# A change to a kernel

A Trainium2 kernel in raw Bass. Each change is traced through the code before it is run; then its result is given, and at the end why.

## The inputs

From the reference program:

~~~python
D_MODEL = 1024
BATCH = 1
SEQ = 256
DEPTH = 2
EPS = 1e-6
PLE_DIM = 256
N_BRANCHES = 4
CONV_CH = 512
CONV_K = 31
SSM_HEADS = 8
SSM_HEAD_DIM = 64
SSM_INNER = SSM_HEADS * SSM_HEAD_DIM
SSM_GROUPS = 2
SSM_STATE = 64
SSM_CONV = 5
SSM_CONV_CH = SSM_INNER + 2 * SSM_GROUPS * SSM_STATE
SSM_CHUNK = 128
ATT_PATTERNS = ((128, 1), (512, 4), (2048, 16))
ATT_GROUPS = len(ATT_PATTERNS)
ATT_HEADS = 8
ATT_HEAD_DIM = 64
ATT_WIDTH = ATT_HEADS * ATT_HEAD_DIM
REL_BUCKETS = 32
REL_MAX_DIST = 1024
FNET_GROUPS = 4
FNET_GROUP_DIM = 128
FNET_WIDTH = FNET_GROUPS * FNET_GROUP_DIM
FFN_DIM = 2816
N_EXPERTS = 8
TOP_K = 2
EXPERT_DIM = 3584
ATT_IN_COLS = 3 * ATT_GROUPS * ATT_WIDTH
CONV_IN_COLS = 2 * CONV_CH
SSM_IN_COLS = SSM_INNER + SSM_CONV_CH + 2 * SSM_HEADS
FNET_IN_COLS = FNET_WIDTH
OFF_CONV = ATT_IN_COLS
OFF_SSM = OFF_CONV + CONV_IN_COLS
OFF_FNET = OFF_SSM + SSM_IN_COLS
IN_COLS = OFF_FNET + FNET_IN_COLS
kernel_name = 'hybrid_parallel_mixer_encoder'
~~~

The reference program's inputs, by name, type and shape:

~~~text
x: float32 [1, 256, 1024]
p: float32 [2, 1, 256, 256]
rel_bias: float32 [32, 24]
norm_mix: float32 [2, 1024]
w_in: float32 [2, 1024, 7440]
conv_dw: float32 [2, 31, 512]
conv_dw_b: float32 [2, 512]
conv_ln_g: float32 [2, 512]
conv_ln_b: float32 [2, 512]
conv_out: float32 [2, 512, 1024]
ssm_conv_w: float32 [2, 5, 768]
ssm_conv_b: float32 [2, 768]
ssm_a_log: float32 [2, 2, 8]
ssm_dt_bias: float32 [2, 2, 8]
ssm_d: float32 [2, 8]
ssm_norm: float32 [2, 512]
ssm_out: float32 [2, 512, 1024]
attn_out: float32 [2, 512, 1024]
fnet_out: float32 [2, 512, 1024]
w_gate: float32 [2, 4, 1024, 1024]
b_gate: float32 [2, 4, 1024]
w_out: float32 [2, 1024, 1024]
norm_ffn: float32 [2, 1024]
ffn_w1: float32 [1, 1024, 2816]
ffn_w3: float32 [1, 1024, 2816]
ffn_w2: float32 [1, 2816, 1024]
moe_router: float32 [1, 1024, 8]
moe_w1: float32 [1, 8, 1024, 3584]
moe_w3: float32 [1, 8, 1024, 3584]
moe_w2: float32 [1, 8, 3584, 1024]
ple_gate: float32 [2, 1024, 1024]
ple_proj: float32 [2, 256, 1024]
final_norm: float32 [1024]
~~~

## The kernel

This version passes the check below. Parts that the changes do not touch are left out, as marked.

~~~python
from contextlib import ExitStack
import math
import numpy as np
import concourse.bass as bass
from concourse import mybir
F32 = mybir.dt.float32
F32R = mybir.dt.float32r
I32 = mybir.dt.int32
U32 = mybir.dt.uint32
ACT = mybir.ActivationFunctionType
ALU = mybir.AluOpType
AX_X = mybir.AxisListType.X
P = 128
D_MODEL = 1024
SEQ = 256
DEPTH = 2
EPS = 1e-6
PLE_DIM = 256
N_BRANCHES = 4
CONV_CH, CONV_K = 512, 31
SSM_HEADS, SSM_HEAD_DIM, SSM_GROUPS, SSM_STATE, SSM_CONV = 8, 64, 2, 64, 5
# ... lines 22 to 24 left out
ATT_GROUPS, ATT_HEADS, ATT_HEAD_DIM = 3, 8, 64
ATT_WIDTH = ATT_HEADS * ATT_HEAD_DIM
REL_BUCKETS, REL_MAX_DIST = 32, 1024
FNET_GROUPS, FNET_GROUP_DIM = 4, 128
FNET_WIDTH = FNET_GROUPS * FNET_GROUP_DIM
FFN_DIM, N_EXPERTS, EXPERT_DIM = 2816, 8, 3584
# ... lines 31 to 35 left out
KT = D_MODEL // P
TT = SEQ // P
CT = CONV_CH // P
XT = SSM_CONV_CH // P
# ... lines 40 to 43 left out
BLK = 2048
RING = 6
COLS = BLK // KT
PROJ_BLOCKS = 29
BRANCH_BLOCKS = 6
MIX_BLOCKS = PROJ_BLOCKS + N_BRANCHES * BRANCH_BLOCKS + 4
MIX_ROUNDS = 10
DENSE_CHUNKS = FFN_DIM // COLS
EXP_CHUNKS = EXPERT_DIM // COLS
# ... lines 53 to 58 stand in the diff
DENSE_UNITS, PASS_UNITS = 6 * DENSE_CHUNKS, 6 * EXP_CHUNKS
DENSE_BLOCKS = 3 * DENSE_CHUNKS
FIRST_BLOCKS = 4
FIRST_UNITS = 4
MAX_PASSES = 2 * N_EXPERTS
# ... lines 64 to 86 left out
N_PROJ = 59
# ... lines 88 to 93 left out
HB = N_BRANCHES // 2
LATE_BLOCKS = HB * BRANCH_BLOCKS + 4
EARLY_BLOCKS = 17
BRANCH_UNITS, LATE_UNITS = 2 * BRANCH_BLOCKS, 2 * LATE_BLOCKS
# ... lines 98 to 101 left out
def trunk_program(nc, x, wm, wd, we, wp, pk_in, cst_in, onehot, relb, out):
    ctx = ExitStack()
    with ctx:
        def sb(name, shape, dt=F32):
            return ctx.enter_context(nc.sbuf_tensor(name, shape, dt))
        def sem(name):
            return ctx.enter_context(nc.semaphore(name))
        scratch = nc.dram_tensor("bias_rows", [ATT_HEADS, ATT_GROUPS, 2 * SEQ], F32)
        with nc.sbuf_tensor("ring", [P, RING, BLK], F32) as ring:
# ... lines 111 to 113 left out
        xn = sb("xn", [P, KT, SEQ])
        mix = sb("mix", [P, KT, SEQ])
        pk = sb("params_sb", [P, PK])
        cst = sb("constants_sb", [P, CK])
        gs = sb("gs", [P, 2, SEQ])
        gt = sb("gt", [P, 2, SEQ])
# ... lines 120 to 122 left out
        cnt = sb("cnt", [P, 4])
        passes_sb = sb("passes", [P, 1], I32)
# ... lines 125 to 128 left out
        def msb(name, shape, dt=F32):
            return mixers.enter_context(nc.sbuf_tensor(name, shape, dt))
# ... lines 131 to 169 left out
        xhi = sb("xhi", [P, KT, SEQ], F32R)
        whi = sb("whi", [P, SLOTS, UNIT], F32R)
        wlo = sb("wlo", [P, SLOTS, UNIT], F32R)
        xlo = sb("xlo", [P, KT, SEQ], F32R)
        hhi = sb("hhi", [P, 2, 2, SEQ], F32R)
        hlo = sb("hlo", [P, 2, 2, SEQ], F32R)
        hs, hid = gs, gt
        yx = sb("yx", [P, D_MODEL])
        gat = sb("gat", [P, TT, P])
        gatw = sb("gatw", [P, TT, P])
        sca = sb("sca", [P, SEQ])
# ... lines 181 to 190 left out
        onehot_sb = ybr_flat[0:REL_BUCKETS + 1, 0:n_oh].rearrange("p (g c) -> p g c", g=ATT_GROUPS)
        relb_sb = ybr_flat[0:REL_BUCKETS + 1, n_oh:n_oh + ATT_GROUPS * ATT_HEADS]
        rows_sb = ybr_flat[0:ATT_HEADS, 2048:2048 + n_oh].rearrange("p (g c) -> p g c", g=ATT_GROUPS)
        ps = ctx.enter_context(nc.psum_tensor("ps", [P, 8 * 512], F32))
        def bank(b, lo=0, n=512):
            return ps[:, 512 * b + lo:512 * b + lo + n]
        def par(name, i=0, n=1):
            return pk[:, AT[name] + i:AT[name] + i + n]
        def con(name, i=0, n=P):
            return cst[:, CAT[name] + i:CAT[name] + i + n]
        s_loaded = [sem(f"ring_loaded{i}") for i in range(RING)]
# ... lines 202 to 204 left out
        s_relT = sem("bias_rows_product")
        s_relL = sem("bias_inputs_loaded")
        s_relC = sem("bias_rows_copied")
        s_relW = sem("bias_rows_written")
        s_pk = sem("params_loaded")
        s_h = sem("h_with_ffn")
        s_hr = sem("h_tile_ready")
        s_sq = sem("squares_ready")
# ... lines 213 to 216 left out
        s_xn = sem("xn_ready")
        s_pj = sem("proj_tile_ready")
# ... lines 219 to 266 left out
        s_wo = sem("w_out_tile_ready")
        s_th = sem("late_unit_hi")
        s_tl = sem("late_unit_lo")
        s_eh = sem("early_unit_hi")
        s_ed = sem("early_unit_lo")
        s_eih = sem("early_input_hi")
        s_eil = sem("early_input_lo")
# ... lines 274 to 279 left out
        s_wh = sem("weight_unit_hi")
        s_wl = sem("weight_unit_lo")
        s_wu = sem("weight_unit_used")
# ... lines 283 to 299 left out
        s_st = sem("scatter_transposed")
# ... lines 301 to 306 stand in the diff
        s_out = sem("out_written")
        s_step = sem("pool_step")
        def wait_block(eng, r, j):
            eng.wait_ge(s_loaded[j % RING], (r + (j // RING + 1)) * 16)
        def load_block(eng, j, src, used=None):
# ... lines 312 to 318 left out
        def mixer_used(l, j):
            if j < PROJ_BLOCKS:
                return s_pj, l * N_PROJ + (2 * j + 2 + (1 if j >= 9 else 0))
            if j < MIX_BLOCKS - LATE_BLOCKS:
                b, k = divmod(j - PROJ_BLOCKS, BRANCH_BLOCKS)
                return s_br, l * (N_BRANCHES * KT) + (b * KT + (2, 4, 4, 6, 8, 8)[k])
            return s_tl, l * LATE_UNITS + 2 * (j - (MIX_BLOCKS - LATE_BLOCKS) + 1)
# ... lines 326 to 332 stand in the diff
            return 2 * j + 2 + (1 if j >= 9 else 0)
        def tile_w(j, half):
            return [ring[:, j % RING, k * COLS + half * P:k * COLS + half * P + P] for k in range(KT)]
        block = ctx.enter_context(nc.Block())
        @block.sync
        def _(sp):
# ... lines 339 to 341 left out
            sp.dma_start(pk[:, :], pk_in[0]).then_inc(s_pk, 16)
            def load_ple(l, used):
                for j in range(PLE_BLOCKS):
# ... lines 345 to 363 stand in the diff
                        for j in range(RING):
                            load_block(sp, j, wd[i * RING + j], split_used(i * RING + j))
                    for j in range(3):
                        load_block(sp, j, wd[DENSE_CHUNKS // 2 * RING + j], split_used(DENSE_BLOCKS - 3 + j))
# ... lines 368 to 374 stand in the diff
                        for j in range(FIRST_BLOCKS, FIRST_BLOCKS + RING):
                            load_block(sp, j, we[i * RING + j], split_used(i * RING + (n * RING + DENSE_BLOCKS + j)))
# ... lines 377 to 387 left out
                    with sp.If(n > N_EXPERTS):
                        with sp.Fori(0, N_EXPERTS * PASS_ROUNDS) as i:
                            load_round(i, N_EXPERTS * PASS_ROUNDS)
# ... lines 391 to 399 stand in the diff
                for k, (a, b) in enumerate(zip(lhs, rhs)):
                    m = pe.matmul(dst, a, b, start=k == 0, stop=k == len(lhs) - 1)
                return m
            def norm_sum(k, j):
                pe.wait_ge(s_sq, k * KT + (j + 1))
                m = pe.matmul(bank(7, 0, SEQ), con("ones"), mix[:, j, :], start=j == 0, stop=j == KT - 1,
                              skip_group_check=True)
                if j == KT - 1:
                    m.then_inc(s_ms, 1)
            def project(l):
                base = l * N_PROJ
                def room(t):
                    if t >= 4:
                        pe.wait_ge(s_pf, base + (t - 3))
                def weights(j, k, lo, n):
# ... lines 415 to 426 stand in the diff
                    for half in range(2):
# ... lines 428 to 430 left out
                def token_major(j, t):
                    for tt in range(TT):
                        room(t + tt)
# ... lines 434 to 444 stand in the diff
                room(t)
                pe.wait_ge(s_pk, l * 16 + 16)
# ... lines 447 to 455 left out
                for j in range(11, 17):
# ... lines 457 to 462 stand in the diff
                    wait_block(pe, l * LAYER0_ROUNDS, j)
# ... lines 464 to 615 left out
            def three(dst, lhs, rhs, first, last):
                pe.matmul(dst, lhs[0], rhs[0], start=first, stop=False, skip_group_check=True)
                pe.matmul(dst, lhs[0], rhs[1], start=False, stop=False, skip_group_check=True)
                return pe.matmul(dst, lhs[1], rhs[0], start=False, stop=last, skip_group_check=True)
            def both(hi, lo, *at):
                return hi[at], lo[at]
# ... lines 622 to 647 left out
            def mix_out(l):
                pe.wait_ge(s_bm, (l + 1) * (N_BRANCHES * KT) + 2)
                units = l * LATE_UNITS + HB * BRANCH_UNITS
                for m_ in range(KT):
                    if m_ >= 4:
                        pe.wait_ge(s_hr, l * (2 * KT) + (m_ - 3))
                    for u in range(2):
                        unit = m_ // 2 * 2 + u
                        pe.wait_ge(s_tl, units + (unit + 1))
                        for k in range(4 * u, 4 * u + 4):
# ... lines 658 to 664 stand in the diff
                        norm_sum(l * 2 + 1, m_ - 2)
                norm_sum(l * 2 + 1, KT - 2)
# ... lines 667 to 720 left out
            def experts(passes):
# ... lines 722 to 740 left out
                def scatter(n, m_):
                    pe.wait_ge(s_ea, n * KT + (m_ + 1))
                    pe.matmul(bank(6 + m_ % 2, 0, SEQ), yx[:, m_ * P:m_ * P + P], sca[:, :],
                              start=True, stop=True).then_inc(s_eo, 1)
# ... lines 745 to 801 left out
                done = pe.snap(passes, min_val=N_EXPERTS, max_val=MAX_PASSES)
# ... lines 803 to 839 stand in the diff
                ssm_prep(l)
                query_key_heads(l)
                ssm_out(l)
# ... lines 843 to 891 stand in the diff
                    early_highs(2 * pair + 4)
# ... lines 893 to 1005 left out
            def attention(l):
# ... lines 1007 to 1011 left out
                for j in range(2):
# ... lines 1013 to 1022 stand in the diff
            def late_first(l):
# ... lines 1024 to 1026 left out
            def branches(l):
                free_after = (2, 2, 4, 4, 4, 4, 6, 6, 8, 8, 8, 8)
                with act.Fori(HB, N_BRANCHES) as b:
                    done = l * (N_BRANCHES * KT) + b * KT
# ... lines 1031 to 1043 left out
                            highs_of(6 + (0, 2, 6)[m_ // 2], (2, 4, 2)[m_ // 2])
                act.wait_ge(s_br, (l + 1) * (N_BRANCHES * KT))
# ... lines 1046 to 1055 stand in the diff
                act.wait_ge(s_wu, units + (u + 1))
                lo = (first + u) % 2 * UNIT
                act.activation(whi[:, slot, :], ring[:, j % RING, lo:lo + UNIT], ACT.Copy).then_inc(s_wh, 1)
            def highs(units, first, n, r, j):
                for u in range(n):
                    high(units, first, u, r, j + (first % 2 + u) // 2)
            def dense():
# ... lines 1063 to 1069 stand in the diff
                        act.wait_ge(s_hm, c)
                    act.activation(hs[:, :, :], ps[:, 0:1024].rearrange("p (b t) -> p b t", b=2)[:, :, 0:SEQ],
# ... lines 1072 to 1093 left out
            def experts():
                act.wait_ge(s_rr, 1)
                n_p = act.value_load(passes_sb[0:1, 0:1], min_val=N_EXPERTS, max_val=MAX_PASSES)
                def tokens(n):
                    for j in range(2):
                        act.wait_ge(s_xg, n * 2 + (j + 1))
                        act.activation(xhi[:, 4 * j:4 * j + 4, 0:P], bank(6 + j).rearrange("p (c t) -> p c t", c=4),
                                       ACT.Copy).then_inc(s_xgc, 1)
                def sums(n):
# ... lines 1103 to 1111 stand in the diff
                    r = q * PASS_ROUNDS + r0
                    def chunk(k, cc, j, rr):
                        act.wait_ge(s_wu, u0 + (SLOTS if cc == 0 else k * 6 + (SLOTS - 2)))
                        act.wait_ge(s_hm, c0 + k)
                        act.activation(hs[:, 0, :], bank(cc % 2, 0, SEQ), ACT.Silu).then_inc(s_si, 1)
                        highs(u0 + (k * 6 + 4), 2, 2, rr, j)
                        if cc == EXP_CHUNKS - 2:
                            act.wait_ge(s_st, q + 1)
                            act.activation(sca[:, :], bank(6, 0, SEQ), ACT.Copy).then_inc(s_stc, 1)
                        act.wait_ge(s_ht, c0 + k + (1 - DENSE_CHUNKS))
                        act.activation(hhi[:, cc % 2, :, 0:P], bank(2 + cc % 2, 0, SEQ).rearrange(
                            "p (h t) -> p h t", h=2), ACT.Copy).then_inc(s_hh, 1)
                        if cc == 0:
                            sums(q)
                        for u in range(2, 6):
                            high(u0 + (k * 6 + 4), 2, u, rr, j + u // 2)
                    for k in range(4):
                        chunk(k, k, 4 + 3 * k, r)
                    with act.Fori(2, EXP_CHUNKS // 2 - 1) as i:
                        for c in range(2):
                            chunk(i * 2 + c, 4 + c, 4 + 3 * c, r + i)
                    k = EXP_CHUNKS - 2
                    chunk(k, k, 4 + 3 * k, r)
# ... lines 1135 to 1186 stand in the diff
                for u in range(2):
                    dve.wait_ge(s_eh, l * (2 * EARLY_BLOCKS) + (2 * j + u + 1))
                    cols = slice(u * UNIT, u * UNIT + UNIT)
                    dve.tensor_tensor(ring_lo[:, j % RING, cols], ring[:, j % RING, cols],
                                      whi[:, (2 * j + u) % SLOTS, :], ALU.subtract).then_inc(s_ed, 1)
            def glu_pair(l, pair):
                dve.wait_ge(s_pf, l * N_PROJ + (4 * pair + 4))
# ... lines 1194 to 1205 stand in the diff
                glu_pair(l, 0)
                early_low(l, 5)
                early_low(l, 6)
                glu_pair(l, 1)
            def conv(l, first, last):
                n = l * (CT * CONV_K)
                for op in range(first, last):
# ... lines 1213 to 1215 left out
                    col = par("conv_dw", op)
# ... lines 1217 to 1418 left out
            def attention(l):
                with dve.Fori(0, HB) as i:
# ... lines 1421 to 1430 stand in the diff
                    dve.wait_ge(s_ih, l * KT + (first + k + 1))
                    dve.tensor_tensor(xlo[:, 2 * k:2 * k + 2, :], src[:, 2 * k:2 * k + 2, :], xhi[:, 2 * k:2 * k + 2, :],
                                      ALU.subtract).then_inc(s_il, 1)
            def branches(l):
# ... lines 1435 to 1437 left out
                with dve.Fori(HB, N_BRANCHES) as b:
                    units = l * LATE_UNITS + b * BRANCH_UNITS + (-HB * BRANCH_UNITS)
# ... lines 1440 to 1447 left out
                    for m_ in range(0, KT, 2):
                        gated(l, b, m_, 4, 4)
                        gated(l, b, m_ + 1, 4, 4)
                        if m_ < 6:
# ... lines 1452 to 1461 stand in the diff
            def low(units, first, u, r, j):
                slot = (first + u) % SLOTS
                dve.wait_ge(s_wh, units + (u + 1))
                lo = (first + u) % 2 * UNIT
                dve.tensor_tensor(wlo[:, slot, :], ring[:, j % RING, lo:lo + UNIT], whi[:, slot, :],
                                  ALU.subtract).then_inc(s_wl, 1)
            def lows(units, first, n, j):
# ... lines 1469 to 1479 stand in the diff
                        dve.wait_ge(s_hl, c)
# ... lines 1481 to 1493 left out
                        chunk(i * 2 + (c + 1), (c + 1) % 2, 6, i * 12 + (14 + 6 * c), 7 + 3 * c)
# ... lines 1495 to 1504 stand in the diff
                    nonlocal done
# ... lines 1506 to 1518 left out
                        link(dve.tensor_scalar(oh[:, tt, c, :], con("experts", 0, N_EXPERTS), topf[:, tt, c:c + 1], None,
                                               ALU.is_equal))
# ... lines 1521 to 1547 left out
            def experts():
# ... lines 1549 to 1562 left out
                def add(n, m_):
                    dve.wait_ge(s_eo, n * KT + (m_ + 1))
                    if m_ == 0:
# ... lines 1566 to 1573 stand in the diff
                    def chunk(k, cc, j):
# ... lines 1575 to 1595 left out
                    chunk(k, k, 4 + 3 * k)
# ... lines 1597 to 1623 stand in the diff
                conv(l, 8, 16)
# ... lines 1625 to 1638 left out
                ssm_out(l)
# ... lines 1640 to 1653 stand in the diff
                pad = PAD if t is glu else SPAD
# ... lines 1655 to 1659 left out
            def load_bias(l, i, slot):
                for tt in range(TT):
                    src = bass.AP(tensor=scratch.ap().tensor,
                                  offset=(i * 2 + slot) * (ATT_GROUPS * 2 * SEQ) + tt * P,
# ... lines 1664 to 1670 stand in the diff
                pool.wait_ge(s_pj, l * N_PROJ + T_Q)
                pool.sem_inc(s_step, 1)
                with pool.Fori(0, SSM_HEADS // SSM_GROUPS) as hh:
                    pool.wait_ge(s_dtc, l * DTC + DTC)
                    n = l * SSM_HEADS + hh * 2
                    for g in range(SSM_GROUPS):
                        pool.wait_ge(s_r, n + (g + 1))
                        for d in range(2):
                            for tt in range(TT):
                                col = dta[:, tt, bass.ds(hh + (d * SSM_HEADS + g * 4), 1)]
# ... lines 1681 to 1738 left out
    norm = 1.0 / math.sqrt(SEQ * FNET_GROUP_DIM)
# ... lines 1740 to 1742 left out
             "before": t[:, None] < t[None], "ones": np.ones((P, P)), "slots": np.tile(t, (P, 1)),
# ... lines 1744 to 1749 left out
        half, hb = window // (2 * dil), REL_BUCKETS // 2
# ... lines 1751 to 1808 left out
~~~

## The check

Each version is built for the chip and then run in the instruction-level simulator with its race detector on. The run must end, and the outputs must be finite and agree with the reference within bounds. A version can fail by a data race, a semaphore race, a deadlock, NaN or inf, wrong values, a read of memory that it has not written, or a refusal by the build. The simulator fills memory that was never written with NaN and refuses most reads of bytes that still belong to an earlier tile.

## Change 1, to the kernel above

~~~diff
--- before.py
+++ after.py
@@ -53,6 +53,9 @@
 DENSE_ROUNDS = (3 * DENSE_CHUNKS + RING - 1) // RING
 PASS_ROUNDS = 3 * EXP_CHUNKS // RING
 PLE_BLOCKS = 5
+PLE_UNITS = 2 * (PLE_BLOCKS - 1)
+PLE_SLOT = (0, 1, 2, 3, 4, 5, 2, 3)
+OUT_SLOT = (0, 1, 2, 3, 4, 5, 2, 3)
 LAYER0_ROUNDS = MIX_ROUNDS + DENSE_ROUNDS + 1
 UNIT = BLK // 2
 SLOTS = 6
@@ -301,6 +304,11 @@
         s_stc = sem("scatter_copied")
         s_eo = sem("expert_out_tile")
         s_ea = sem("expert_out_added")
+        s_pp = sem("ple_projections_ready")
+        s_uh = sem("ple_unit_hi")
+        s_ul = sem("ple_unit_lo")
+        s_phh = sem("ple_input_hi")
+        s_phl = sem("ple_input_lo")
         s_pl = sem("ple_tile_ready")
         s_pg = sem("ple_gate_ready")
         s_pt = sem("ple_term_ready")
@@ -326,7 +334,9 @@
         def split_used(block):
             return s_wl, 2 * block + (2 - 2 * RING)
         def ple_used(l, j):
-            return s_pl, l * KT + (KT + (KT if j == PLE_BLOCKS - 1 else 2 * j + 2))
+            return (s_pp, l + 1) if j == PLE_BLOCKS - 1 else (s_ul, l * PLE_UNITS + 2 * j + 2)
+        def ple_round(l):
+            return LAYER0_ROUNDS + MIX_ROUNDS + 1 if l else MIX_ROUNDS + DENSE_ROUNDS
         def xn_high(k):
             return (hhi if k < KT // 2 else hlo)[:, k % 4 // 2, k % 2, :]
         def proj_tiles(j):
@@ -345,19 +355,19 @@
                     load_block(sp, j, wp[l, j], used(j))
                 for j in range(PLE_BLOCKS, RING):
                     skip_block(sp, j, used(j))
-            with sp.Fori(0, DEPTH) as l:
+            for l in range(DEPTH):
                 for j in range(MIX_BLOCKS):
-                    if j < PLE_BLOCKS:
-                        used = ple_used(l - 1, j)
+                    if j < RING:
+                        used = ple_used(l - 1, j) if l and j < PLE_BLOCKS else None
                     else:
-                        used = mixer_used(l, j - RING) if j >= RING else None
+                        used = mixer_used(l, j - RING)
                     load_block(sp, j, wm[l, j], used)
                 for j in range(MIX_BLOCKS, MIX_ROUNDS * RING):
                     skip_block(sp, j, mixer_used(l, j - RING))
                 def first_used(j):
                     at = MIX_ROUNDS * RING - RING + j
                     return mixer_used(l, at) if at < MIX_BLOCKS else None
-                with sp.If(l < 1):
+                if l < 1:
                     for j in range(RING):
                         load_block(sp, j, wd[j], first_used(j))
                     with sp.Fori(1, DENSE_CHUNKS // 2) as i:
@@ -368,7 +378,7 @@
                     for j in range(3, RING):
                         skip_block(sp, j, split_used(DENSE_BLOCKS - 3 + j))
                     load_ple(0, lambda j: split_used(DENSE_BLOCKS + 3 + j) if j < 3 else None)
-                with sp.Else():
+                else:
                     for j in range(RING):
                         load_block(sp, j, we[j], first_used(j))
                     def load_round(i, n):
@@ -391,9 +401,10 @@
                         finish(MAX_PASSES)
                     with sp.Else():
                         finish(N_EXPERTS)
-            sp.wait_ge(s_xn, KT * (2 * DEPTH + 1))
-            sp.dma_start(out, xn[:, :, :]).then_inc(s_out, 16)
-            sp.wait_ge(s_out, 16)
+            for j in range(0, KT, 2):
+                sp.wait_ge(s_xn, KT * (2 * DEPTH) + j + 2)
+                sp.dma_start(out[:, j:j + 2, :], xn[:, j:j + 2, :]).then_inc(s_out, 16)
+            sp.wait_ge(s_out, 16 * KT // 2)
         @block.tensor
         def _(pe):
             def chain(dst, lhs, rhs):
@@ -415,12 +426,21 @@
                     at = (k % 4) * COLS + lo
                     return (whi[:, (2 * j + k // 4) % SLOTS, at:at + n],
                             ring_lo[:, j % RING, k * COLS + lo:k * COLS + lo + n])
+                def first_block():
+                    for k in range(KT):
+                        if k % 4 == 0:
+                            pe.wait_ge(s_ed, l * (2 * EARLY_BLOCKS) + (k // 4 + 1))
+                        if k % 2 == 0:
+                            pe.wait_ge(s_eil, l * 4 + (k // 2 + 1))
+                        for half in range(2):
+                            m = three(bank(half, 0, SEQ), weights(0, k, half * P, P), (xn_high(k), xlo[:, k, :]),
+                                      k == 0, k == KT - 1)
+                            if k == KT - 1:
+                                m.then_inc(s_pj, 1)
                 def product(dst, j, operands, first):
                     for k in range(KT):
                         if first and k % 4 == 0:
                             pe.wait_ge(s_ed, l * (2 * EARLY_BLOCKS) + (2 * j + k // 4 + 1))
-                        if first and j == 0 and k % 2 == 0:
-                            pe.wait_ge(s_eil, l * 4 + (k // 2 + 1))
                         m = three(dst, *operands(k), k == 0, k == KT - 1)
                     m.then_inc(s_pj, 1)
                 def feature_major(j, t):
@@ -434,11 +454,13 @@
                         sl = slice(tt * P, tt * P + P)
                         product(bank((t + tt) % 4, 0, COLS), j,
                                 lambda k: ((xn_high(k)[:, sl], xlo[:, k, sl]), weights(j, k, 0, COLS)), tt == 0)
-                pe.wait_ge(s_xn, l * (2 * KT) + KT)
-                t = 0
-                for j in range(7):
+                first_block()
+                t = 2
+                for j in range(1, 7):
                     feature_major(j, t)
                     t += 2
+                    if l == 0 and j == 3:
+                        bias_rows()
                 for j in range(7, 9):
                     token_major(j, t)
                     t += 2
@@ -457,6 +479,13 @@
                     token_major(j, t)
                     t += 2
                 assert t == T_Q
+            def bias_rows():
+                pe.wait_ge(s_relL, 32)
+                for g in range(ATT_GROUPS):
+                    m = pe.matmul(ps[0:ATT_HEADS, (4 + g) * 512:(4 + g) * 512 + 512],
+                                  relb_sb[:, g * ATT_HEADS:(g + 1) * ATT_HEADS],
+                                  onehot_sb[:, g, :], start=True, stop=True)
+                m.then_inc(s_relT, 1)
             def query_key(l, t):
                 j = 17 + t // 2
                 if t % 2 == 0:
@@ -658,7 +687,7 @@
                             if k % 2 == 0:
                                 pe.wait_ge(s_il, l * KT + (4 + k // 2 + 1))
                             col = (k % 4) * COLS + (m_ % 2) * P
-                            m = three(bank(m_ % 4, 0, SEQ), both(whi, wlo, slice(None), unit % SLOTS, slice(col, col + P)),
+                            m = three(bank(m_ % 4, 0, SEQ), both(whi, wlo, slice(None), OUT_SLOT[unit], slice(col, col + P)),
                                       both(xhi, xlo, slice(None), k), k == 0, k == KT - 1)
                     m.then_inc(s_wo, 1)
                     if m_ >= 2:
@@ -803,37 +832,46 @@
                 pe.wait_ge(s_edc, done + 1)
                 pe.wait_ge(s_stc, done + 1)
                 for m_ in range(KT):
-                    scatter(done, m_)
+                    if m_ >= 4:
+                        pe.wait_ge(s_h, KT + (m_ - 3))
+                    pe.matmul(bank(4 + m_ % 4, 0, SEQ), yx[:, m_ * P:m_ * P + P], sca[:, :],
+                              start=True, stop=True).then_inc(s_eo, 1)
             def ple(l, passes):
-                pe.wait_ge(s_h, l + 1)
-                r = l * (LAYER0_ROUNDS - DENSE_ROUNDS) + pe.snap(passes, min_val=0, max_val=MAX_PASSES) * PASS_ROUNDS \
-                    + l + (MIX_ROUNDS + DENSE_ROUNDS)
-                wait_block(pe, r, 4)
+                r = ple_round(l)
+                if l:
+                    r = pe.snap(passes, min_val=0, max_val=MAX_PASSES) * PASS_ROUNDS + r
+                wait_block(pe, r, PLE_BLOCKS - 1)
                 for m_ in range(KT):
-                    if m_ % 2 == 0:
-                        wait_block(pe, r, m_ // 2)
+                    m = chain(bank(m_ // 2, m_ % 2 * SEQ, SEQ),
+                              [ring[:, PLE_BLOCKS - 1, c * D_MODEL + m_ * P:c * D_MODEL + m_ * P + P]
+                               for c in range(PLE_DIM // P)],
+                              [par("p", c * SEQ, SEQ) for c in range(PLE_DIM // P)])
+                m.then_inc(s_pp, 1)
+                for m_ in range(KT):
+                    if m_ >= 3:
+                        pe.wait_ge(s_pg, l * KT + (m_ - 2))
+                    for k in range(KT):
+                        u = m_ // 2 * 2 + k // 4
+                        if m_ % 2 == 0 and k % 4 == 0:
+                            pe.wait_ge(s_ul, l * PLE_UNITS + (u + 1))
+                        if m_ == 0 and k % 2 == 0:
+                            pe.wait_ge(s_phl, l * 4 + (k // 2 + 1))
+                        col = (k % 4) * COLS + (m_ % 2) * P
+                        m = three(bank(4 + m_ % 3, 0, SEQ), both(whi, wlo, slice(None), PLE_SLOT[u], slice(col, col + P)),
+                                  both(xhi, xlo, slice(None), k), k == 0, k == KT - 1)
+                    m.then_inc(s_pl, 1)
                     if m_ >= 2:
-                        pe.wait_ge(s_pt, l * KT + (m_ - 1))
-                    chain(bank(2 * (m_ % 2), 0, SEQ), [ring[:, 4, c * D_MODEL + m_ * P:c * D_MODEL + m_ * P + P]
-                                                      for c in range(PLE_DIM // P)],
-                          [par("p", c * SEQ, SEQ) for c in range(PLE_DIM // P)])
-                    m = chain(bank(2 * (m_ % 2) + 1, 0, SEQ), tile_w(m_ // 2, m_ % 2), [h[:, k, :] for k in range(KT)])
-                    m.then_inc(s_pl, 1)
-            pe.sem_inc(s_pl, KT)
+                        norm_sum(l * 2 + 2, m_ - 2)
+                norm_sum(l * 2 + 2, KT - 2)
+                norm_sum(l * 2 + 2, KT - 1)
             pe.sem_inc(s_wu, SLOTS)
             pe.sem_inc(s_r, 2)
             pe.sem_inc(s_s, 1)
             passes = pe.alloc_register("passes_pe")
-            pe.wait_ge(s_relL, 32)
-            for g in range(ATT_GROUPS):
-                m = pe.matmul(ps[0:ATT_HEADS, g * 512:g * 512 + 512],
-                              relb_sb[:, g * ATT_HEADS:(g + 1) * ATT_HEADS],
-                              onehot_sb[:, g, :], start=True, stop=True)
-            m.then_inc(s_relT, 1)
             pe.wait_ge(s_cst, 16)
             for j in range(KT):
                 norm_sum(0, j)
-            with pe.Fori(0, DEPTH) as l:
+            for l in range(DEPTH):
                 project(l)
                 fnet(l)
                 x_token_major(l)
@@ -843,49 +881,62 @@
                 attention(l)
                 branches(l)
                 mix_out(l)
-                pe.reg_mov(passes, 0)
-                with pe.If(l < 1):
+                if l < 1:
                     dense()
-                with pe.Else():
+                else:
                     route()
                     experts(passes)
                 ple(l, passes)
-                for j in range(KT):
-                    norm_sum(l * 2 + 2, j)
         @block.scalar
         def _(act):
-            def squares(ready):
-                for j in range(KT):
-                    if ready is not None:
-                        act.wait_ge(s_hr, ready + (j + 1))
-                    act.activation(mix[:, j, :], h[:, j, :], ACT.Square).then_inc(s_sq, 1)
+            def square(ready, j):
+                if ready is not None:
+                    act.wait_ge(s_hr, ready + (j + 1))
+                act.activation(mix[:, j, :], h[:, j, :], ACT.Square).then_inc(s_sq, 1)
             def norm_root(k):
                 act.wait_ge(s_var, k + 1)
                 act.activation(rms_t[:, 1, :], rms_t[:, 0, :], ACT.Sqrt).then_inc(s_sd, 1)
+            def early_high(l, j):
+                if j < EARLY_BLOCKS:
+                    if j >= 3:
+                        act.wait_ge(s_pj, l * N_PROJ + proj_tiles(j - 3))
+                    elif l:
+                        act.wait_ge(s_pl, (l - 1) * KT + (2, KT, 6)[j])
+                    act.wait_ge(s_loaded[j % RING], (l * LAYER0_ROUNDS + (j // RING + 1)) * 16)
+                    for u in range(2):
+                        act.activation(whi[:, (2 * j + u) % SLOTS, :], ring[:, j % RING, u * UNIT:u * UNIT + UNIT],
+                                       ACT.Copy).then_inc(s_eh, 1)
             def project(l):
                 base = l * N_PROJ
                 def tile(t, dst, func=ACT.Copy, rows=(0, SEQ)):
                     act.wait_ge(s_pj, base + (t + 1))
                     act.activation(dst, bank(t % 4, *rows), func).then_inc(s_pf, 1)
                 def early_highs(j):
-                    if j < EARLY_BLOCKS:
-                        if j >= 3:
-                            act.wait_ge(s_pj, base + proj_tiles(j - 3))
-                        act.wait_ge(s_loaded[j % RING], (l * LAYER0_ROUNDS + (j // RING + 1)) * 16)
-                        for u in range(2):
-                            act.activation(whi[:, (2 * j + u) % SLOTS, :], ring[:, j % RING, u * UNIT:u * UNIT + UNIT],
-                                           ACT.Copy).then_inc(s_eh, 1)
-                early_highs(0)
-                early_highs(1)
-                for k in range(4):
-                    act.wait_ge(s_xn, l * (2 * KT) + (2 * k + 2))
-                    act.activation((hhi if k < 2 else hlo)[:, k % 2, :, :], xn[:, 2 * k:2 * k + 2, :],
-                                   ACT.Copy).then_inc(s_eih, 1)
+                    early_high(l, j)
+                def input_highs(first, last):
+                    for k in range(first, last):
+                        act.wait_ge(s_xn, l * (2 * KT) + (2 * k + 2))
+                        act.activation((hhi if k < 2 else hlo)[:, k % 2, :, :], xn[:, 2 * k:2 * k + 2, :],
+                                       ACT.Copy).then_inc(s_eih, 1)
+                if l == 0:
+                    early_highs(0)
+                    input_highs(0, 2)
+                    early_highs(1)
+                    input_highs(2, 4)
+                else:
+                    early_highs(1)
+                    input_highs(0, 4)
                 early_highs(2)
                 act.wait_ge(s_pk, l * 16 + 16)
                 for pair in range(2):
                     for c in range(2):
                         tile(4 * pair + c, glu_a[:, pair, c, :])
+                    if l == 0 and pair == 1:
+                        act.wait_ge(s_relT, 1)
+                        act.activation(rows_sb, ps[0:ATT_HEADS, 4 * 512:7 * 512].rearrange("p (g c) -> p g c", g=3),
+                                       ACT.Copy).then_inc(s_relC, 1)
+                        act.wait_ge(s_relC, 1)
+                        act.dma_start(scratch.ap(), rows_sb).then_inc(s_relW, 16)
                     early_highs(2 * pair + 3)
                     for c in range(2):
                         tile(4 * pair + 2 + c, glu_s[:, pair, c, :], ACT.Sigmoid)
@@ -1013,10 +1064,10 @@
                     m = act.activation(ybr[:, ATT * CT + 2 * j:ATT * CT + 2 * j + 2, ::-1],
                                        bank(j).rearrange("p (c t) -> p c t", c=2), ACT.Copy)
                 m.then_inc(s_yba, 1)
-            def late_high(u, r, j):
+            def late_high(u, r, j, slot=None):
                 act.wait_ge(s_loaded[j % RING], (r + (j // RING + 1)) * 16)
                 lo = u % 2 * UNIT
-                act.activation(whi[:, u % SLOTS, :], ring[:, j % RING, lo:lo + UNIT], ACT.Copy).then_inc(s_th, 1)
+                act.activation(whi[:, u % SLOTS if slot is None else slot, :], ring[:, j % RING, lo:lo + UNIT], ACT.Copy).then_inc(s_th, 1)
             def late_inputs(l):
                 for k in range(4):
                     act.activation(xhi[:, 2 * k:2 * k + 2, :], xn[:, 2 * k:2 * k + 2, :], ACT.Copy).then_inc(s_ih, 1)
@@ -1046,10 +1097,22 @@
                 for k in range(4):
                     act.wait_ge(s_bm, l * (N_BRANCHES * KT) + ((N_BRANCHES - 1) * KT + 2 * k + 4))
                     act.activation(xhi[:, 2 * k:2 * k + 2, :], mix[:, 2 * k:2 * k + 2, :], ACT.Copy).then_inc(s_ih, 1)
-                for u in range(2, 8):
-                    if u >= SLOTS:
-                        act.wait_ge(s_wo, l * KT + 2)
+                for u in range(2, 6):
                     late_high(u, l * LAYER0_ROUNDS + N_BRANCHES, PROJ_BLOCKS + u // 2)
+                for m_ in range(KT):
+                    if m_ == 3:
+                        act.wait_ge(s_wo, l * KT + 4)
+                        for u in range(6, 8):
+                            late_high(u, l * LAYER0_ROUNDS + N_BRANCHES, PROJ_BLOCKS + u // 2, OUT_SLOT[u])
+                    if m_ == 5:
+                        first_highs(l)
+                    square(l * (2 * KT), m_)
+            def first_highs(l):
+                act.wait_ge(s_wo, l * KT + 2)
+                if l == 0:
+                    highs(0, 0, 2, MIX_ROUNDS, 0)
+                else:
+                    highs(DENSE_UNITS, 0, 2, LAYER0_ROUNDS + MIX_ROUNDS, 0)
             def high(units, first, u, r, j):
                 slot = (first + u) % SLOTS
                 act.wait_ge(s_loaded[j % RING], (r + (j // RING + 1)) * 16)
@@ -1063,7 +1126,7 @@
                 for k in range(4):
                     act.wait_ge(s_xn, KT + 2 * k + 2)
                     act.activation(xhi[:, 2 * k:2 * k + 2, :], xn[:, 2 * k:2 * k + 2, :], ACT.Copy).then_inc(s_xh, 1)
-                highs(0, 0, 8, MIX_ROUNDS, 0)
+                highs(2, 2, 6, MIX_ROUNDS, 1)
                 def chunk(c, par_, n, units, r, j, first=False):
                     act.wait_ge(s_wu, (4 if first else c * 6 + 2) + SLOTS)
                     if not first:
@@ -1103,9 +1166,10 @@
                     act.wait_ge(s_wu, n * PASS_UNITS + (DENSE_UNITS + FIRST_UNITS + SLOTS))
                     act.activation(yx[:, :], ps[:, 4 * 512:6 * 512], ACT.Copy).then_inc(s_edc, 1)
                 r0 = LAYER0_ROUNDS + MIX_ROUNDS
+                highs(DENSE_UNITS + 2, 2, 2, r0, 1)
+                highs(DENSE_UNITS + 4, 4, 2, r0, 2)
                 tokens(0)
-                highs(DENSE_UNITS, 0, 4, r0, 0)
-                highs(DENSE_UNITS + 4, 4, 4, r0, 2)
+                highs(DENSE_UNITS + 6, 0, 2, r0, 3)
                 with act.Fori(0, n_p) as q:
                     c0 = q * EXP_CHUNKS + DENSE_CHUNKS
                     u0 = q * PASS_UNITS + (DENSE_UNITS + FIRST_UNITS)
@@ -1135,52 +1199,74 @@
                     tokens(q + 1)
                     chunk(k + 1, k + 1, 7 + 3 * k, r)
                 sums(n_p)
-            def ple(l):
+                return n_p
+            def ple(l, n_p=None):
+                r = ple_round(l)
+                if l:
+                    r = n_p * PASS_ROUNDS + r
+                def unit(u):
+                    j = u // 2
+                    if u >= SLOTS:
+                        act.wait_ge(s_pl, l * KT + 4)
+                    elif l == 0:
+                        act.wait_ge(s_wu, DENSE_UNITS + (u + 1))
+                    act.wait_ge(s_loaded[j], (r + 1) * 16)
+                    act.activation(whi[:, PLE_SLOT[u], :], ring[:, j, u % 2 * UNIT:u % 2 * UNIT + UNIT],
+                                   ACT.Copy).then_inc(s_uh, 1)
+                for u in range(4):
+                    unit(u)
+                for k in range(4):
+                    act.wait_ge(s_h, l * KT + (2 * k + 2))
+                    act.activation(xhi[:, 2 * k:2 * k + 2, :], h[:, 2 * k:2 * k + 2, :], ACT.Copy).then_inc(s_phh, 1)
+                unit(4)
+                unit(5)
                 for m_ in range(KT):
-                    act.wait_ge(s_pl, l * KT + (KT + m_ + 1))
+                    if m_ == 3:
+                        unit(6)
+                        unit(7)
+                    if m_ == 5 and l < DEPTH - 1:
+                        early_high(l + 1, 0)
+                    act.wait_ge(s_pl, l * KT + (m_ + 1))
                     if m_ >= 2:
                         act.wait_ge(s_pt, l * KT + (m_ - 1))
-                    act.activation(gs[:, m_ % 2, :], bank(2 * (m_ % 2) + 1, 0, SEQ), ACT.Tanh,
-                                   scale=0.5).then_inc(s_pg, 1)
+                    act.activation(gs[:, m_ % 2, :], bank(4 + m_ % 3, 0, SEQ), ACT.Tanh, scale=0.5).then_inc(s_pg, 1)
+                    if m_ >= 1:
+                        square(l * (2 * KT) + KT, m_ - 1)
+                square(l * (2 * KT) + KT, KT - 1)
             act.dma_start(relb_sb, relb).then_inc(s_relL, 16)
             act.wait_ge(s_x, 16)
-            squares(None)
-            act.wait_ge(s_relT, 1)
-            act.activation(rows_sb, ps[0:ATT_HEADS, 0:3 * 512].rearrange("p (g c) -> p g c", g=3),
-                           ACT.Copy).then_inc(s_relC, 1)
-            act.wait_ge(s_relC, 1)
-            act.dma_start(scratch.ap(), rows_sb).then_inc(s_relW, 16)
-            with act.Fori(0, DEPTH) as l:
+            for j in range(KT):
+                square(None, j)
+            for l in range(DEPTH):
                 norm_root(l * 2)
                 project(l)
                 fnet(l)
                 query_key_heads(l)
                 attention(l)
                 branches(l)
-                squares(l * (2 * KT))
                 norm_root(l * 2 + 1)
-                with act.If(l < 1):
+                if l < 1:
                     dense()
-                with act.Else():
+                    ple(l)
+                else:
                     route()
-                    experts()
-                ple(l)
-                squares(l * (2 * KT) + KT)
-                with act.If(l < DEPTH - 1):
+                    ple(l, experts())
+                if l < DEPTH - 1:
                     act.dma_start(pk[:, :], pk_in[DEPTH - 1]).then_inc(s_pk, 16)
             norm_root(2 * DEPTH)
         @block.vector
         def _(dve):
             def gain(k, j):
                 return cst[:, bass.ds(k * KT + (CAT["gains"] + j), 1)]
-            def norm(k):
+            def norm_scale(k):
                 dve.wait_ge(s_ms, k + 1)
                 dve.tensor_scalar(rms_t[:, 0, :], bank(7, 0, SEQ), 1.0 / D_MODEL, EPS, ALU.mult,
                                   ALU.add).then_inc(s_var, 1)
                 dve.wait_ge(s_sd, k + 1)
                 dve.reciprocal(rstd[:, :], rms_t[:, 1, :]).then_inc(s_rs, 1)
                 dve.wait_ge(s_rs, k + 1)
-                for j in range(KT):
+            def norm_out(k, first, last):
+                for j in range(first, last):
                     dve.scalar_tensor_tensor(out=xn[:, j, :], in0=h[:, j, :], scalar=gain(k, j), in1=rstd[:, :],
                                              op0=ALU.mult, op1=ALU.mult).then_inc(s_xn, 1)
             def early_low(l, j):
@@ -1194,12 +1280,20 @@
                 dve.tensor_tensor(glu[:, 2 * pair:2 * pair + 2, PAD:PAD + SEQ], glu_a[:, pair, :, :],
                                   glu_s[:, pair, :, :], ALU.mult).then_inc(s_glu, 1)
             def early(l):
-                for k in range(4):
+                def input_low(k):
                     dve.wait_ge(s_eih, l * 4 + (k + 1))
                     dve.tensor_tensor(xlo[:, 2 * k:2 * k + 2, :], xn[:, 2 * k:2 * k + 2, :],
                                       (hhi if k < 2 else hlo)[:, k % 2, :, :], ALU.subtract).then_inc(s_eil, 1)
-                    if k == 0:
-                        early_low(l, 0)
+                norm_scale(l * 2)
+                norm_out(l * 2, 0, 4)
+                if l == 0:
+                    early_low(l, 0)
+                input_low(0)
+                norm_out(l * 2, 4, 6)
+                input_low(1)
+                norm_out(l * 2, 6, 8)
+                input_low(2)
+                input_low(3)
                 for j in range(1, 5):
                     early_low(l, j)
                 dve.wait_ge(s_pk, l * 16 + 16)
@@ -1421,10 +1515,11 @@
                     dve.wait_ge(s_mz, l + 1)
                     for half in range(2):
                         pair(l, i, half)
-            def late_low(units, u, j):
+            def late_low(units, u, j, slot=None):
+                slot = u % SLOTS if slot is None else slot
                 dve.wait_ge(s_th, units + (u + 1))
                 lo = u % 2 * UNIT
-                dve.tensor_tensor(wlo[:, u % SLOTS, :], ring[:, j % RING, lo:lo + UNIT], whi[:, u % SLOTS, :],
+                dve.tensor_tensor(wlo[:, slot, :], ring[:, j % RING, lo:lo + UNIT], whi[:, slot, :],
                                   ALU.subtract).then_inc(s_tl, 1)
             def input_low(l, first, src):
                 for k in range(4):
@@ -1452,10 +1547,15 @@
                             lows_of(6 + (0, 2, 6)[m_ // 2], (2, 4, 2)[m_ // 2])
                 dve.wait_ge(s_bm, (l + 1) * (N_BRANCHES * KT) + 2)
                 input_low(l, 4, mix)
-                for u in range(2, 8):
+                for u in range(2, 6):
                     late_low(l * LATE_UNITS + HB * BRANCH_UNITS, u, PROJ_BLOCKS + u // 2)
             def mix_out(l):
                 for m_ in range(KT):
+                    if m_ == 4:
+                        for u in range(6, 8):
+                            late_low(l * LATE_UNITS + HB * BRANCH_UNITS, u, PROJ_BLOCKS + u // 2, OUT_SLOT[u])
+                    if m_ == 6:
+                        lows(l * DENSE_UNITS, 0, 2, 0)
                     dve.wait_ge(s_wo, l * KT + (m_ + 1))
                     dve.scalar_tensor_tensor(out=h[:, m_, :], in0=bank(m_ % 4, 0, SEQ), scalar=0.5, in1=h[:, m_, :],
                                              op0=ALU.mult, op1=ALU.add).then_inc(s_hr, 1)
@@ -1469,11 +1569,18 @@
                 for u in range(n):
                     low(units, first, u, 0, j + (first % 2 + u) // 2)
             def dense():
-                for k in range(4):
+                def input_low(k):
                     dve.wait_ge(s_xh, k + 1)
                     dve.tensor_tensor(xlo[:, 2 * k:2 * k + 2, :], xn[:, 2 * k:2 * k + 2, :], xhi[:, 2 * k:2 * k + 2, :],
                                       ALU.subtract).then_inc(s_xl, 1)
-                lows(0, 0, 8, 0)
+                norm_out(1, 0, 4)
+                input_low(0)
+                norm_out(1, 4, 6)
+                input_low(1)
+                norm_out(1, 6, 8)
+                input_low(2)
+                input_low(3)
+                lows(2, 2, 6, 1)
                 def chunk(c, par_, n, units, j, first=False):
                     dve.wait_ge(s_si, c + 1)
                     if not first:
@@ -1495,10 +1602,12 @@
                 c = DENSE_CHUNKS - 2
                 chunk(c, c % 2, 4, 8 + 6 * c, 4 + 3 * c)
                 chunk(c + 1, (c + 1) % 2, 0, 0, 0)
+                for u in range(4):
+                    ple_low(0, u)
                 dve.wait_ge(s_wu, DENSE_UNITS + SLOTS)
                 for m_ in range(KT):
-                    i = dve.tensor_tensor(h[:, m_, :], h[:, m_, :], bank(4 + m_ // 2, (m_ % 2) * SEQ, SEQ), ALU.add)
-                i.then_inc(s_h, 1)
+                    dve.tensor_tensor(h[:, m_, :], h[:, m_, :], bank(4 + m_ // 2, (m_ % 2) * SEQ, SEQ),
+                                      ALU.add).then_inc(s_h, 1)
             def route():
                 done = 0
                 def link(i, s=s_rc):
@@ -1566,8 +1675,10 @@
                         dve.wait_ge(s_ea, n * KT + 2)
                     dve.tensor_tensor(h[:, m_, :], h[:, m_, :], bank(6 + m_ % 2, 0, SEQ), ALU.add).then_inc(s_ea, 1)
                 one_hots(0)
+                lows(DENSE_UNITS + 2, 2, 2, 1)
+                lows(DENSE_UNITS + 4, 4, 2, 2)
                 tokens(0)
-                lows(DENSE_UNITS, 0, 8, 0)
+                lows(DENSE_UNITS + 6, 0, 2, 3)
                 with dve.Fori(0, n_p) as q:
                     c0 = q * EXP_CHUNKS + DENSE_CHUNKS
                     u0 = q * PASS_UNITS + (DENSE_UNITS + FIRST_UNITS)
@@ -1597,27 +1708,43 @@
                     tokens(q + 1)
                     chunk(k + 1, k + 1, 7 + 3 * k)
                 for m_ in range(KT):
-                    add(n_p, m_)
-                dve.memset(cnt[:, 3:4], 0.0).then_inc(s_h, 1)
+                    dve.wait_ge(s_eo, n_p * KT + (m_ + 1))
+                    dve.tensor_tensor(h[:, m_, :], h[:, m_, :], bank(4 + m_ % 4, 0, SEQ), ALU.add).then_inc(s_h, 1)
+                for u in range(4):
+                    ple_low(1, u)
+            def ple_low(l, u):
+                dve.wait_ge(s_uh, l * PLE_UNITS + (u + 1))
+                lo = u % 2 * UNIT
+                dve.tensor_tensor(wlo[:, PLE_SLOT[u], :], ring[:, u // 2, lo:lo + UNIT], whi[:, PLE_SLOT[u], :],
+                                  ALU.subtract).then_inc(s_ul, 1)
             def ple(l):
-                dve.wait_ge(s_h, l + 1)
+                for k in range(4):
+                    dve.wait_ge(s_phh, l * 4 + (k + 1))
+                    dve.tensor_tensor(xlo[:, 2 * k:2 * k + 2, :], h[:, 2 * k:2 * k + 2, :], xhi[:, 2 * k:2 * k + 2, :],
+                                      ALU.subtract).then_inc(s_phl, 1)
+                ple_low(l, 4)
+                ple_low(l, 5)
+                dve.wait_ge(s_pp, l + 1)
                 for m_ in range(KT):
+                    if m_ == 3:
+                        ple_low(l, 6)
+                        ple_low(l, 7)
+                    if m_ == 6 and l < DEPTH - 1:
+                        early_low(l + 1, 0)
                     dve.wait_ge(s_pg, l * KT + (m_ + 1))
-                    dve.scalar_tensor_tensor(out=mix[:, m_, :], in0=gs[:, m_ % 2, :], scalar=1.0,
-                                             in1=bank(2 * (m_ % 2), 0, SEQ), op0=ALU.add, op1=ALU.mult).then_inc(s_pt, 1)
-                dve.wait_ge(s_pt, l * KT + KT)
-                for m_ in range(KT):
-                    dve.scalar_tensor_tensor(out=h[:, m_, :], in0=mix[:, m_, :], scalar=0.5, in1=h[:, m_, :],
+                    dve.scalar_tensor_tensor(out=gt[:, m_ % 2, :], in0=gs[:, m_ % 2, :], scalar=1.0,
+                                             in1=bank(m_ // 2, m_ % 2 * SEQ, SEQ), op0=ALU.add,
+                                             op1=ALU.mult).then_inc(s_pt, 1)
+                    dve.wait_ge(s_pt, l * KT + (m_ + 1))
+                    dve.scalar_tensor_tensor(out=h[:, m_, :], in0=gt[:, m_ % 2, :], scalar=0.5, in1=h[:, m_, :],
                                              op0=ALU.mult, op1=ALU.add).then_inc(s_hr, 1)
             dve.sem_inc(s_bm, 2)
             dve.sem_inc(s_ea, 2)
             dve.wait_ge(s_zero, 2)
             dve.wait_ge(s_cst, 16)
-            with dve.Fori(0, DEPTH) as l:
-                norm(l * 2)
-                dve.wait_ge(s_pk, l * 16 + 16)
+            for l in range(DEPTH):
+                early(l)
                 dve.tensor_scalar(half_b[:, :], par("b_gate", 0, N_BRANCHES * KT), 0.5, None, ALU.mult)
-                early(l)
                 early_low(l, 7)
                 conv(l, 0, 8)
                 early_low(l, 8)
@@ -1640,14 +1767,16 @@
                 attention(l)
                 branches(l)
                 mix_out(l)
-                norm(l * 2 + 1)
-                with dve.If(l < 1):
+                norm_scale(l * 2 + 1)
+                if l < 1:
                     dense()
-                with dve.Else():
+                else:
+                    norm_out(l * 2 + 1, 0, KT)
                     route()
                     experts()
                 ple(l)
-            norm(2 * DEPTH)
+            norm_scale(2 * DEPTH)
+            norm_out(2 * DEPTH, 0, KT)
         @block.gpsimd
         def _(pool):
             for t in (glu, xbcp):
@@ -1664,7 +1793,7 @@
                                   ap=[[1, P], [2 * SEQ, ATT_GROUPS], [1, SEQ]])
                     dst = bias[slot][:, tt, :].rearrange("p (g k) -> p g k", g=ATT_GROUPS)
                     pool.dma_start(dst, src).then_inc(s_bia[slot], 16)
-            with pool.Fori(0, DEPTH) as l:
+            for l in range(DEPTH):
                 pool.wait_ge(s_glu, l * 2 + 1)
                 pool.sem_inc(s_step, 1)
                 load_bias(l, 0, 0)
~~~

### Trace

**1. The hunks, in order.**
- Constants: `PLE_UNITS` = 8, `PLE_SLOT` and `OUT_SLOT` = (0,1,2,3,4,5,2,3). Five semaphores are new.
- SP: `ple_used` now names `s_pp` / `s_ul`. `ple_round` is new, layers are unrolled, and the output leaves in four DMAs.
- PE `project`: `first_block` writes banks 0 and 1. `bias_rows` moves after block 3, to banks 4 to 6.
- PE `mix_out`: `OUT_SLOT`. Final scatter: banks 4 to 7, paced by `s_h`.
- PE `ple`: projections in banks 0 to 3, split gate products in banks 4 to 6, `norm_sum` in bank 7.
- ACT: `square` interleaved, `early_high` prefetched, `first_highs`, PLE splits into `whi` and `xhi`.
- DVE: matching lows into `wlo`, `xlo` and `ring_lo`; per-tile `s_h`; PLE through `gt`.

**2. `bias_rows`.** PE writes banks 4 to 6 after `wait_ge(s_relL, 32)`, while the projections use `t % 4` and the norm uses bank 7. ACT waits `s_relT` 1 after tiles 4 and 5, copies, waits `s_relC`, then issues the DMA. PE needs only blocks 0 to 3 (tiles 0 to 7) first. Tile 7 needs `s_pf` 4, and ACT gives that in pair 0. There is no cycle. The later wait on `s_relW` is left out.

**3. First block.** With `pe.wait_ge(s_xn, ...)` gone, who orders `hhi`, `hlo` and `xlo`? For k=0 PE waits `s_ed` 1 and `s_eil` 1, for k=6 `s_eil` 4. DVE raises `s_eil` only after `s_eih`. The operands are ordered. The two halves have separate banks, so neither start flag clears the other's bits.

**4. `mix_out` slots.** Units 6 and 7 take slots 2 and 3, last read by tiles 2 and 3. ACT has `wait_ge(s_wo, l * KT + 4)`, and DVE reaches its lows at `m_ == 4` after waiting four tiles. Ring block: (29+3)%6 = 2, and 56%6 = 2. The round gives 4+6 = 10, which is right.

Could it deadlock? PE tile 3 needs only units 2 and 3, plus square 1, which ACT has issued before its own `m_ == 3`. PE tile 6 needs `s_tl` unit 7, supplied at DVE `m_ == 4`. No cycle.

**5. First FFN units.** `first_highs` waits `s_wo` 2 and fills slots 0 and 1. `wd[0]` reuses block 54, whose `mixer_used` is `s_tl` 28, raised by unit 3 of w_out. `highs(2, 2, 6, MIX_ROUNDS, 1)` fills slots 2,3,4,5,0,1. The first four follow `s_xn` of norm 1, hence all of `mix_out`; the last two wait `s_wu` 7 and 8, real uses. In layer 1 the 2+2+2+2 calls give the same slots 0 to 5, 0, 1 and blocks 0 to 3 as before.

**6. PLE, layer 0.** Dense has 66 units; the last six (60 to 65) sit in slots 0 to 5. `act.wait_ge(s_wu, DENSE_UNITS + (u + 1))`, less the initial 6, means 60+u+1 units used, so slot u is free. Every dense unit is consumed by PE after its low, so the DVE reads of `whi` are covered too. Units 6 and 7 wait `s_pl` 4. Bank 4+m%3 is rewritten after `s_pg` m-2, the tanh of tile m-3. `gs` is rewritten after `s_pt` m-1. The two groups in each projection bank run one after the other; the second `first_mm` clears bits, not data (the Trainium skill, PSUM), and the first group is complete.

**7. Next layer's prefetch.** `early_high(1, 0)` waits `s_pl` 2, which frees slots 0 and 1. Block 1 waits `s_pl` 8 (slots 2 and 3, units 6 and 7), block 2 waits 6. `wm[1,0]` waits `s_ul` 2 and `wm[1,4]` waits `s_pp` 1. `pk` reloads after square 7, hence after `s_hr` of the last tile. These close.

**8. Final scatter.** Tiles 0 to 3 no longer wait `s_ea`. Banks 4 and 5 are freed by `s_edc`. In banks 6 and 7 ACT's token copy precedes `sums(n_p)`. DVE `tokens(q + 1)` precedes its last chunk. Tiles 4 to 7 wait `s_h` KT+(m-3), the add out of the same bank.

**9. PLE, layer 1: who frees `whi` slots 0 and 1?** Here `unit(0)` has neither branch; only `act.wait_ge(s_loaded[j], (r + 1) * 16)` stands before the write. The preceding ACT wait is in `sums(n_p)`: `s_wu` ≥ 84n + 66 + 4 + 6, i.e. 84n + 4 expert units used.

How many were written? The prologue makes 8. Each of 14 chunks makes 6: `highs(u0 + (k * 6 + 4), 2, 2, ...)` and `high(..., 2, u, ...)` for u = 2..5. The total is 84n + 8. So four units, 84n+4 to 84n+7, are split but not covered by that use count. Their slots are 4, 5, 0 and 1.

For n=8 the last chunk writes units 674 to 679. Unit 678 goes to slot 0 and unit 679 to slot 1. DVE must read each in `low`: `ring - whi[:, slot, :]`, raising `s_wl`.

**10. Is that DVE read ordered before ACT's new write?** In steady state ACT overwrites unit e after PE's use of e, and PE's use follows the low. Units 678 and 679 lie outside the count, so `s_wu` says nothing about their lows. The PLE load into ring slot 0 protects block 42n (units 84n and 84n+1); units 84n+6 and 84n+7 are block 42n+3, in ring slot 3. `unit(0)` and `unit(1)` wait only on `s_loaded[0]`. The exact wait inside `finish` is left out.

PE's last down product uses units 84n+2 and 84n+3. ACT splits the remaining four only after the hidden-input copy that raises `s_hh`. If DVE keeps that order, its lows of 678 and 679 follow its last hidden low, and the chain PE → `s_wu` → ACT does not include them. The DVE chunk body is left out, so its order cannot be fixed from the print. Engines are unsynchronised except through semaphores (the Trainium skill, Architecture), so ACT's position after its own `high` does not order DVE's read.

**11. The other slots.** Slots 4 and 5 are written by `unit(4)` and `unit(5)` after ACT waits `s_h` KT+8, raised by DVE after its chunks. Those are ordered. `wlo` is written by DVE itself, after PE's uses. Slots 2 and 3 held units 84n+2 and 84n+3, which are counted as used. Only slots 0 and 1 remain open. Layer 0 has an explicit wait; layer 1 relies on `sums`.

**12. Output.** SP waits `s_xn` 32+j+2 for each pair, then `s_out` 64 for four DMAs. It closes.

**13. Weighing.** No cycle, slot error or count error showed in the printed lines. The open point is ACT's layer-1 write of `whi[:, 0:2]` against DVE's lows of the last prefetched expert units. No printed wait orders them, though left-out lines could. The forecast is a data race there, with moderate confidence.

Verdict before the run: it fails with a data race (chance of passing: 45 in 100).

### Result

The version failed with a data race.

~~~text
RaceCondition: Single-core race (core 0)
WRITE(whi) without proper synchronization with prior op READ(whi) which is DVE instruction #2457, but this WRITE is only synchronized with DVE instructions through #2454.
Prior Instruction I-12430 : DVE TensorTensor wait:S[weight_unit_hi]>=R[DVE_tmp_12427] out=[dt.float32r@wlo_set:[[6144, 128], [1, 1024]]] in=[dt.float32@ring_set+6144:[[12288, 128], [1, 1024]], dt.float32r@whi_set:[[6144, 128], [1, 1024]]] op=AluOpType.subtract  update:S[weight_unit_lo]++1
Current Instruction I-9540 : ACT Activation wait:S[ring_loaded0]>=R[Activation_tmp_9537] out=[dt.float32r@whi_set:[[6144, 128], [1, 1024]]] in=[dt.float32@ring_set:[[12288, 128], [1, 1024]], 0, 1, 0] func=ActivationFunctionType.Copy  update:S[ple_unit_hi]++1
~~~

## Trying a fix

Steps 9 and 10 found it: ACT's write is `unit(0)` into `whi` slot 0, and DVE #2457, reading ring offset 6144 (slot 3), is the low of unit 84n+6. ACT is ordered only through #2454. Layer 1 needs an `s_wl` wait before `unit(0)` and `unit(1)`.

~~~diff
--- before.py
+++ after.py
@@ -1211,4 +1211,6 @@
                     elif l == 0:
                         act.wait_ge(s_wu, DENSE_UNITS + (u + 1))
+                    elif u < 2:
+                        act.wait_ge(s_wl, n_p * PASS_UNITS + (DENSE_UNITS + SLOTS + u + 1))
                     act.wait_ge(s_loaded[j], (r + 1) * 16)
                     act.activation(whi[:, PLE_SLOT[u], :], ring[:, j, u % 2 * UNIT:u % 2 * UNIT + UNIT],
~~~

Every low raises `s_wl` once, so 66 + 84n + 7 and + 8 are exactly the lows of units 84n+6 and 84n+7; + 8 is also the final total, so the wait can be met. ACT has split both units already, and those lows should need nothing that ACT does later. Slots 2 to 5 keep their own ordering. The main risk is a second fault in the layer-1 tail, which this race stopped from being seen. Chance of passing: 84 in 100.

The patched version passed the check.

The run confirms, for its own pass count n, that `s_wl` can reach 84n+73 and 84n+74, and that the simulator then finds no race through layer 1's PLE and the output; the patched version was not run on a chip. For the check the patch cures the fault, and the change stays whole. `unit(0)` can no longer run before the low of unit 84n+6, nor `unit(1)` before that of unit 84n+7. No run tested the wait of `unit(1)` alone.

## Why change 1 failed

The rule, from the Trainium skill's architecture page, is that engines are ordered only through semaphores. A use count on PE covers DVE only as far as the increments that PE waited for; DVE's lows of units that PE never uses can come after those, as they do here. Before the change these lines were safe because PLE wrote no `whi`: PE took the gate weights straight from the ring.

On a chip a clobbered read would spoil only `wlo` of a surplus unit, which `ple_low(1, 0)` rewrites before PE's PLE reads it.

On a chip. Only the checker objects to this; by the code and the pages no harm to the result on a chip follows (not run).

The trace in hindsight. Steps 9 and 10 decided it, and their counts hold. Step 10 left `finish` and the DVE chunk body open because those lines are left out; the message settles that nothing there orders the read. Steps 2 and 8 also leaned on left-out lines. Slot 1 is not named in the message and is likely the same fault; the patched version waits there too. Its pass clears the other places for the simulator. The trace did not ask whether the racing value is ever used.

To carry over. When a new phase reuses slots of a prefetching loop, count units split against units used: surplus units have no consumer, so the consumer's semaphore need not cover the other engine's reads of them. Wait on that engine's own count, or on any semaphore ordered after those reads, as slots 4 and 5 do with `s_h`.
